# A change to a kernel

A Trainium2 kernel in raw Bass. Each change is traced through the code before it is run; then its result is given, and at the end why.

## The inputs

From the reference program:

~~~python
D_MODEL = 1024
BATCH = 1
SEQ = 2048
DEPTH = 1
CHUNK = 64
EPS = 1e-6
NEG = -1e30
A_HEADS = 8
A_KV_HEADS = 2
A_HEAD_DIM = 64
A_WINDOW = 128
A_WIN_CHUNKS = A_WINDOW // CHUNK
B_HEADS = 8
B_HEAD_DIM = 64
B_KV_RANK = 128
IDX_HEADS = 8
IDX_DIM = 64
TOPK_MAX = 256
Q_BLOCK = 128
REL_BUCKETS = 32
REL_MAX_DIST = 128
N_BIAS_HEADS = A_HEADS + B_HEADS
D_FF = ((-(-8 * D_MODEL // 3)) + 255) // 256 * 256
A_Q_W = A_HEADS * A_HEAD_DIM
A_KV_W = A_KV_HEADS * A_HEAD_DIM
B_Q_W = B_HEADS * B_HEAD_DIM
IDX_Q_W = IDX_HEADS * IDX_DIM
SPLITS = [A_Q_W, A_KV_W, A_KV_W, B_Q_W, B_KV_RANK, IDX_Q_W, IDX_DIM, IDX_HEADS, D_MODEL, D_MODEL]
D_IN = sum(SPLITS)
kernel_name = "hybrid_swa_sink_dsa_gated_trunk"
_drawn_inputs = setup_inputs
def setup_inputs(seed: int = 0) -> dict:
    key = jax.random.key(seed)
    ks = jax.random.split(key, 20)
    f32 = jnp.float32
    def nrm(k, shape, scale):
        return jax.random.normal(k, shape, f32) * scale
    def gain(k, shape):
        return 1.0 + 0.02 * jax.random.normal(k, shape, f32)
    return {
        "x": jax.random.normal(ks[0], (BATCH, SEQ, D_MODEL), f32),
        "norm1_g": gain(ks[1], (DEPTH, D_MODEL)),
        "w_in": nrm(ks[2], (DEPTH, D_MODEL, D_IN), D_MODEL ** -0.5),
        "rel_bias": nrm(ks[3], (REL_BUCKETS, N_BIAS_HEADS), 0.5),
        "sinks": nrm(ks[4], (DEPTH, A_HEADS), 0.5),
        "kv_norm_g": gain(ks[5], (DEPTH, B_KV_RANK)),
        "w_uk": nrm(ks[6], (DEPTH, B_KV_RANK, B_HEAD_DIM), B_KV_RANK ** -0.5),
        "w_uv": nrm(ks[7], (DEPTH, B_KV_RANK, B_HEAD_DIM), B_KV_RANK ** -0.5),
        "w_branch_a": nrm(ks[8], (DEPTH, A_Q_W, D_MODEL), A_Q_W ** -0.5),
        "w_branch_b": nrm(ks[9], (DEPTH, B_Q_W, D_MODEL), B_Q_W ** -0.5),
        "w_out": nrm(ks[10], (DEPTH, D_MODEL, D_MODEL), D_MODEL ** -0.5),
        "norm2_g": gain(ks[11], (DEPTH, D_MODEL)),
        "w_ffn_gate": nrm(ks[12], (DEPTH, D_MODEL, D_FF), D_MODEL ** -0.5),
        "w_ffn_up": nrm(ks[13], (DEPTH, D_MODEL, D_FF), D_MODEL ** -0.5),
        "w_ffn_down": nrm(ks[14], (DEPTH, D_FF, D_MODEL), D_FF ** -0.5),
        "norm_f_g": gain(ks[15], (D_MODEL,)),
    }
def setup_inputs(seed=0):
    import zlib
    import numpy as np
    out = dict(_drawn_inputs(seed))
    spreads = {}
    factors = {'norm1_g': 5.125, 'sinks': 8.0, 'kv_norm_g': 8.0, 'norm2_g': 3.851, 'norm_f_g': 2.862}
    for name, (base, spread) in spreads.items():
        noise = np.random.default_rng([zlib.crc32(name.encode()), seed]).standard_normal(out[name].shape)
        drawn = base * np.exp(spread * noise) if base else spread * noise
        out[name] = __import__('jax').numpy.asarray(drawn.astype(out[name].dtype))
    for name, factor in factors.items():
        out[name] = (out[name] * factor).astype(out[name].dtype)
    return out
~~~

## The kernel

This version passes the check below. Parts that the changes do not touch are left out, as marked.

~~~python
import numpy as np
import concourse.bass as bass
from concourse import mybir
from contextlib import ExitStack
P = 128
ROWS = 512
JT = ROWS // P
HEADS, HD = 8, 64
KVH = 2
NEG = -1e30
EPS = 1e-6
LOWEST = -3e38
# ... lines 13 to 20 left out
    def made(self, sem, key, by=1):
        self.now[sem.name] = self.now.get(sem.name, 0) + by
        self.seen[(sem.name, key)] = self.now[sem.name]
        return by
    def n(self, sem, key):
        return self.known.get((sem.name, key), 1)
def trunk_program(nc, io, known):
# ... lines 28 to 30 left out
    SEQ, D = x.shape[1], x.shape[2]
    DFF = io["w_ffn_gate"].shape[2]
    NB = SEQ // ROWS
    KT = D // P
# ... lines 35 to 40 left out
    n, made = C.n, C.made
    w_in = io["w_in"][0]
    COL = dict(aq=0, ak=512, av=640, bq=768, lat=1280, iq=1408, ikw=1920, gate=1992)
    with ExitStack() as ctx:
# ... lines 45 to 65 left out
        G1, G2 = (new(s, [P, KT], f32) for s in ("G1", "G2"))
# ... lines 67 to 92 left out
        HThi, HTlo = at("HThi", [P, KT, ROWS], f32r, r3), at("HTlo", [P, KT, ROWS], f32r, r3 + 16384)
# ... lines 94 to 122 left out
        OTB = at("OTB", [P, ET, ROWS], f32, r3)
        SCD = at("SCD", [P, JT, SEQ], f32, rX)
        EQD = at("EQD", [P, JT, 2 * SEQ], bf16, rX)
        CSD = at("CSD", [P, SEQ], f32, rX + 32768)
        MASK = at("MASK", [P, JT, SEQ], bf16, rK)
        OThi = [at(f"OThi{i}", [P, ET, ROWS], f32r, r1 + 16384 * i) for i in range(2)]
        OTlo = [at(f"OTlo{i}", [P, ET, ROWS], f32r, r1 + 8192 + 16384 * i) for i in range(2)]
        XH = at("XH", [P, JT, D], f32, r1)
        X1 = at("X1", [P, JT, D], f32, r1 + 16384)
        SL = at("SL", [P, 2, ROWS], f32, r1)
        SQJ = at("SQJ", [P, ROWS], bf16, rO)
        GFB = at("GFB", [P, D], f32, r3 + 12288)
        H2hi, H2lo = at("H2hi", [P, KT, ROWS], f32r, rQ), at("H2lo", [P, KT, ROWS], f32r, rM)
        GL = at("GL", [P, 2, 2, ROWS], f32, rM)
        M1 = at("M1", [P, 2, ROWS], f32, rM + 8192)
        MGhi, MGlo = at("MGhi", [P, KT, ROWS], f32r, r3), at("MGlo", [P, KT, ROWS], f32r, r3 + 16384)
        FFhi, FFlo = at("FFhi", [P, SLOTS, ROWS], f32r, r3), at("FFlo", [P, SLOTS, ROWS], f32r, r3 + 16384)
        BANK = [ctx.enter_context(nc.psum_tensor(f"BANK{i}", [P, ROWS], f32)) for i in range(4)]
        LP = [ctx.enter_context(nc.psum_tensor(f"LP{i}", [P, LGW], f32)) for i in range(2)]
        def sem(name):
            return ctx.enter_context(nc.semaphore(name))
        ident_in, const_in, ones_set = sem("ident_in"), sem("const_in"), sem("ones_set")
        ftab_ready, ftab_out, tab_in, taba_ready = (sem(s) for s in ("ftab_ready", "ftab_out", "tab_in", "taba_ready"))
        wu_hi, wu_ready = sem("wu_hi"), sem("wu_ready")
        w_in_sem = [sem(f"w_loaded{i}") for i in range(2)]
        w_hi, w_split = sem("w_hi"), sem("w_split")
        bank_full, logits_full, trans_full = sem("bank_full"), sem("logits_full"), sem("trans_full")
        x_in = [sem(f"x_in{j}") for j in range(JT)]
        xr_in = [sem(f"xr_in{j}") for j in range(JT)]
        ss_ready, x_scaled, sq_ready = sem("ss_ready"), sem("x_scaled"), sem("sq_ready")
        var_ready, std_ready, rinv_ready = sem("var_ready"), sem("std_ready"), sem("rinv_ready")
        h_ready, h_hi, h_split = sem("h_ready"), sem("h_hi"), sem("h_split")
        q_hi, q_ready = sem("q_hi"), sem("q_ready")
        k_hi, k_ready, kw_ready, iw_ready = sem("k_hi"), sem("k_ready"), sem("kw_ready"), sem("iw_ready")
        lat_ready, lat_norm, lat_hi, lat_split = sem("lat_ready"), sem("lat_norm"), sem("lat_hi"), sem("lat_split")
        v_hi, v_ready, vat_ready, carried = sem("v_hi"), sem("v_ready"), sem("vat_ready"), sem("carried")
        kat_ready = sem("kat_ready")
        q_out = [sem(f"q_out{i}") for i in range(2)]
        ak_out, va_out, kb_out, vb_out, sc_out = (sem(s) for s in ("ak_out", "va_out", "kb_out", "vb_out", "sc_out"))
        a_in, b_in, sc_in = sem("a_in"), sem("b_in"), sem("sc_in")
        relu_ready, score_added, score_ready = sem("relu_ready"), sem("score_added"), sem("score_ready")
        topk_step, dropped, mask_ready = sem("topk_step"), sem("dropped"), sem("mask_ready")
        threshold_set, tiles_counted = sem("threshold_set"), sem("tiles_counted")
        found_ready, tile_signed, big_set, root_loaded = sem("found_ready"), sem("tile_signed"), sem("big_set"), sem("root_loaded")
        gate_ready = sem("gate_ready")
        gate_out = [sem(f"gate_out{i}") for i in range(2)]
        gate_in = [[sem(f"gate_in{i}{s}") for s in "ab"] for i in range(2)]
        masked, negmax, probs, values_done = sem("masked"), sem("negmax"), sem("probs"), sem("values_done")
        x_copied, sink_ready, sums_whole = sem("x_copied"), sem("sink_ready"), sem("sums_whole")
        inverted, fold_set = sem("inverted"), sem("fold_set")
        pt_hi, pt_ready = sem("pt_hi"), sem("pt_ready")
        o_step, o_ready, ot_ready = sem("o_step"), sem("o_ready"), sem("ot_ready")
        oh_ready, os_ready = sem("oh_ready"), sem("os_ready")
        gated, merged, m_hi, m_split = sem("gated"), sem("merged"), sem("m_hi"), sem("m_split")
        silu_ready, ff_ready, ff_hi, ff_split = (sem(s) for s in ("silu_ready", "ff_ready", "ff_hi", "ff_split"))
        rows_added, rows_squared = sem("rows_added"), sem("rows_squared")
        rows_normed = [sem(f"rows_normed{i}") for i in range(2)]
        gf_in, y_ready = sem("gf_in"), sem("y_ready")
        out_done = [sem(f"out_done{j}") for j in range(JT)]
        LOW4 = [t[:, h * ROWS:(h + 1) * ROWS] for t in LP for h in range(2)]
        TP = [t.rearrange("p (e q) -> p e q", e=4) for t in BANK[1:4]]
        def bank(key):
            return BANK[C.known.get(("bank use", key), 0) % 4]
        def low_bank(key):
            return LOW4[C.known.get(("low use", key), 0) % 4]
        def rows_bank(stage, b, half, j):
            return (bank if half else low_bank)((*stage, b, half, j))
        def rows_job(stage, b, half, q, j):
            return (*stage, b, half, q) if j == JT - 1 else (*stage, b, half, q, j)
        def scores_bank(u, c):
            return low_bank(("lg", u)) if u[0:2] == (0, "b") else logits((u, c))
        def branch_bank(b, m, s):
            return (bank if m > 1 or s else low_bank)(("br", b, m, s))
        def logits(key):
            return LP[(n(logits_full, key) - 1) % 2]
        def trans(key):
            return TP[(n(trans_full, key) - 1) % 3]
        def weights(w, rows, c0, width=P):
            return w[rows[0] * P:(rows[-1] + 1) * P, c0:c0 + width].rearrange("(k p) c -> p k c", p=P)
        def proj_jobs(b, kind, tiles, width=P):
            return [((kind, b, m), weights(w_in, range(KT), COL[kind] + m * P, width)) for m in range(tiles)]
        def ffn_jobs(b, part):
            jobs = []
            for i in part:
                jobs.append((("fg", b, i), weights(io["w_ffn_gate"][0], range(KT), i * P)))
                jobs.append((("fu", b, i), weights(io["w_ffn_up"][0], range(KT), i * P)))
            return jobs + row_jobs(("fd", part[0]), b, io["w_ffn_down"][0], part)
        def row_jobs(stage, b, w, part):
            return [(rows_job(stage, b, half, q, JT - 1), weights(w, part[2 * q:2 * q + 2], half * ROWS, ROWS))
                    for half in range(D // ROWS) for q in range(len(part) // 2)]
        def projections(b):
            jobs = proj_jobs(b, "iq", ET) + proj_jobs(b, "ikw", 1, HD + HEADS) + proj_jobs(b, "lat", 1)
            jobs += proj_jobs(b, "av", 1) + proj_jobs(b, "ak", 1) + proj_jobs(b, "aq", ET) + proj_jobs(b, "bq", ET)
            return jobs + proj_jobs(b, "gate", 2 * KT)
        BRANCHES = [(m + i, s) for m in range(0, KT, 2) for s in range(2) for i in range(2)]
        def output_jobs(b):
            jobs = []
            for m in range(0, KT, 2):
                for s, w in enumerate(("w_branch_a", "w_branch_b")):
                    jobs.append((("br", b, m + 1, s), weights(io[w][0], range(ET), m * P, 2 * P)))
            jobs += row_jobs(("wo",), b, io["w_out"][0], range(KT))
# ... lines 224 to 228 left out
        SECOND += [("gate", m) for m in range(2 * KT)]
# ... lines 230 to 235 left out
        def units(b, kind):
            return [(b, kind, j, h) for j in range(JT) for h in range(0, HEADS, 4 if kind == "a" else 1)]
# ... lines 238 to 242 left out
        def chunks_of(u):
            b, kind, j, _ = u
            return [(0, LGW)] if kind == "a" else chunks(key_tiles(b, kind, j)[0] * P)
# ... lines 246 to 248 left out
        def pair_heads(b, kind, p):
            items = units(b, kind)
# ... lines 251 to 269 left out
        def mask_times(b):
            times = [first_at(b, "a", p) - 6 for p in range(PAIRS)]
            for p in range(PAIRS):
                steps = 2 * len(chunks_of(pair_heads(b, "b", p)[0][1]))
# ... lines 274 to 277 left out
        def score_times(b):
            times = [first_at(b, "a", p) - 9 for p in range(PAIRS)]
            masks, ring, k = mask_times(b)[PAIRS:], 2 if b else 4, 0
            for p in range(PAIRS):
                for _, u, _ in pair_heads(b, "b", p):
                    for c, w in chunks_of(u):
# ... lines 284 to 289 left out
        def exp_times(b):
            times = [first_at(b, "a", p) - 4 for p in range(PAIRS)]
            for p in range(PAIRS):
                i, count = first_at(b, "b", p), len(groups(b, "b", p))
                times += [i - (4 if count > 3 else 3), i - 2]
                if len(chunks_of(pair_heads(b, "b", p)[0][1])) > 1:
# ... lines 296 to 333 left out
        def _(sp):
# ... lines 335 to 344 left out
            def spill_queries(key):
# ... lines 346 to 349 left out
                sp.dma_start(io["qsp"]["ab".index(kind[0]), b, m], QS[r][:, :, :].bitcast(f32).rearrange("p s r -> p (s r)")
                             ).then_inc(q_out[r], 16)
            def spill(key):
                kind, b, m = key
                rows = slice(b * ROWS, (b + 1) * ROWS)
                if kind == "iq" and m == 0 and b + 1 < NB:
                    sp.wait_ge(bank_full, n(bank_full, ("xt", b, KT - 1)))
# ... lines 357 to 377 left out
                if kind == "gate" and m == 2 * KT - 1 and 0 < b < NB - 1:
# ... lines 379 to 401 left out
            def load_queries(b, kind, i):
                s, q = a_in if kind == "a" else b_in, QH[kind][:, 4 * i:4 * i + 4, :].bitcast(f32)
                made(s, (b, 3 + i), 16)
                sp.dma_start(q.rearrange("p (m s) r -> p m (s r)", s=2),
                             io["qsp"]["ab".index(kind), b, 2 * i:2 * i + 2].rearrange("m p c -> p m c")).then_inc(s, 16)
# ... lines 407 to 418 left out
            def first_attention(t):
                if t == 22:
                    load_tables()
                if t == 23:
                    sp.wait_ge(mask_ready, n(mask_ready, (0, JT - 1)))
                    sp.wait_ge(bank_full, n(bank_full, ("iwt", NB - 1)))
                    sp.wait_ge(va_out, n(va_out, NB - 1))
                    for i in range(3):
                        load_window(0, i)
                if t == 24:
                    sp.wait_ge(kb_out, n(kb_out, (NB - 1, 1)))
                    sp.wait_ge(vb_out, n(vb_out, NB - 1))
                    load_keys(0, 2)
                if t == 28:
                    sp.wait_ge(logits_full, n(logits_full, ("idx",) + score_units(NB - 1)[-1][0:4]))
                    load_queries(0, "a", 0)
                    load_queries(0, "a", 1)
                if t == 29:
                    load_keys(0, 0)
                    load_keys(0, 1)
                    spill_scores(NB - 1, 0)
                if t == 30:
                    spill_scores(NB - 1, 1)
                if t == 31:
                    spill_scores(NB - 1, 2)
                if t == 32:
                    spill_scores(NB - 1, 3)
                    load_queries(0, "b", 0)
                    load_queries(0, "b", 1)
            load_x(0)
            LAG, PROJ = 6, NB * len(projections(0))
            for i, (key, src) in enumerate(JOBS):
                k, width = src.shape[1], src.shape[2]
                if LAG <= i < PROJ:
                    spill(JOBS[i - LAG][0])
                if 10 <= i < 26:
                    write_table(i - 10)
                first_attention(i - PROJ + len(projections(NB - 1)))
                if i >= 2:
                    sp.wait_ge(w_split, i - 1)
                if width > P:
                    raw = WRAW[i % 2][:, :, :].rearrange("p (k s) c -> p k (s c)", k=k)
                else:
                    raw = WRAW[i % 2][:, 0:k, 0:width]
                sp.dma_start(raw, src).then_inc(w_in_sem[i % 2], 16)
                b = key[2] if key[0] == "fd" else key[1]
                LAST = PARTS[-1][0]
                if b + 1 < NB:
                    if key[0] == "br" and key[3] and key[2] < KT:
                        sp.wait_ge(bank_full, n(bank_full, ("br", b, 0, 0)))
                        load_scores(b + 1, key[2] // 2)
                    late = [(f, b, m) for m in (FT - 2, FT - 1) for f in ("fg", "fu")] + [("fd", LAST, b, 0, q) for q in range(2)]
                    if key in late:
                        k = late.index(key)
                        if k == 0:
                            sp.wait_ge(mask_ready, n(mask_ready, (b + 1, JT - 1)))
                        (load_window if k < 3 else load_keys)(b + 1, k % 3)
                    if key in (("fd", LAST, b, 0, 2), ("fd", LAST, b, 1, 0)):
                        sp.wait_ge(bank_full, n(bank_full, ("fu", b, FT - 1)))
# ... lines 478 to 483 stand in the diff
                    sp.dma_start(GFB[:, :], io["norm_f_g"].partition_broadcast(P)).then_inc(gf_in, 16)
                if key == ("fd", LAST, b, 1, len(PARTS[-1]) // 2 - 1):
                    for j in range(JT):
                        sp.wait_ge(y_ready, n(y_ready, (b, j)))
                        sp.dma_start(out[0, b * ROWS + j * P:b * ROWS + (j + 1) * P, :], X1[:, j, :]).then_inc(out_done[j], 16)
            for j in range(JT):
                sp.wait_ge(out_done[j], 16 * NB)
        @block.gpsimd
        def _(pool):
            def attend(b, first_job):
                def add_sink(i):
                    u = units(b, "a")[i]
                    h0 = u[3]
                    pool.wait_ge(masked, n(masked, (u, 0)))
                    nc.gpsimd.tensor_tensor(SN[:, i % 4, :], SINK[:, h0:h0 + 4], MX[:, i % 4, :], ALU.subtract
                                            ).then_inc(sink_ready, made(sink_ready, u))
                def whole_sums(kind, q):
                    j, hs = q // 2, slice(4 * (q % 2), 4 * (q % 2) + 4)
                    if kind == "b" and len(chunks_of(units(b, "b")[4 * q])) == 1:
                        return
                    last = (b, "a", 2 * q + 1) if kind == "a" else (units(b, "b")[4 * q + 3], 1)
                    pool.wait_ge(probs, n(probs, last))
                    nc.gpsimd.tensor_tensor(RS[:, j, hs], RS[:, j, hs], ES[:, j, hs], ALU.add
                                            ).then_inc(sums_whole, made(sums_whole, (b, kind, q)))
                if b == 0:
                    pool.wait_ge(ident_in, 16)
                    nc.gpsimd.tensor_tensor(FOLD[:, :], IDENT[:, 0:HD], IDENT[:, HD:P], ALU.add).then_inc(fold_set, 1)
                for i in range(FIRST, len(all_groups(b)) + AFTER):
                    for kind, q in QUADS:
                        if i == quad_end(b, kind, q):
                            whole_sums(kind, q)
                    for u in range(PAIRS // 2):
                        if i == first_at(b, "a", 2 * u + 1) - 6:
                            add_sink(u)
                    if i == first_at(b, "b", 0):
                        split(first_job)
                        split(first_job + 1)
            def split(i):
                src = JOBS[i][1]
                k, width = (src.shape[1], src.shape[2]) if src.shape[2] <= P else (SLOTS, P)
                raw = WRAW[i % 2][:, 0:k, 0:width]
                hi, lo = WHI[i % 2][:, 0:k, 0:width], WLO[i % 2][:, 0:k, 0:width]
                pool.wait_ge(w_in_sem[i % 2], 16 * (i // 2 + 1))
# ... lines 527 to 531 left out
            for i, (key, _) in enumerate(JOBS):
                if key[0] == "br" and key[2:] == (1, 0):
                    attend(key[1], i)
                if key[0] != "br" or key[2] > 1:
                    split(i)
        @block.tensor
        def _(pe):
# ... lines 539 to 572 left out
            def branch(b, m, s, beside=None):
# ... lines 574 to 576 left out
                for c in range(2):
                    dst = take("bank" if m or s else "low", *((m_split, (b, m + c)) if s else (gated, (b, m + c, s))),
                               ("br", b, m + c, s))
# ... lines 580 to 588 left out
                    last.then_inc(bank_full, made(bank_full, ("br", b, m + c, s)))
# ... lines 590 to 697 left out
            def attend(b):
                def queries_keys():
                    pe.wait_ge(a_in, n(a_in, (b, 4)))
                    for u in units(b, "a"):
# ... lines 702 to 704 left out
                        dst = take("logits", masked, (u, 0))
# ... lines 706 to 717 left out
                    for u in units(b, "b"):
# ... lines 719 to 721 left out
                        for c, w in chunks_of(u):
                            dst = take("logits", masked, (u, c)) if b else take("low", masked, (u, c), ("lg", u))
# ... lines 724 to 756 left out
                    for e, t in enumerate(groups(b, kind, p)[g]):
                        v = VA[:, first + t - b * JT + 1, p // 2 % 2, :] if kind == "a" else VB[:, t, :]
                        nc.tensor.matmul(dst, v, PThi[r][:, 2 * e:2 * e + 2, :].rearrange("p h q -> p (h q)"),
                                         start=(t == 0), stop=False, skip_group_check=True)
                        last = nc.tensor.matmul(dst, v, PTlo[r][:, 2 * e:2 * e + 2, :].rearrange("p h q -> p (h q)"),
                                                start=False, stop=(t == tiles - 1), skip_group_check=True)
                    last.then_inc(values_done, made(values_done, key))
                def turn_back(kind, q):
                    dst = take("trans", o_ready, (b, kind, q)).rearrange("p e q -> p (e q)")
                    pe.wait_ge(x_copied, n(x_copied, (b, kind, q)))
                    for h in range(4):
                        last = nc.tensor.matmul(dst[:, h * HD:(h + 1) * HD], XV[q % 2][:, h, :], FOLD[:, :], start=True, stop=True,
                                                skip_group_check=True)
                    last.then_inc(trans_full, made(trans_full, ("x", b, kind, q)))
                def out_transposes(kind, j):
                    dst = take("trans", ot_ready, (b, kind, j))
                    pe.wait_ge(o_ready, n(o_ready, (b, kind, 2 * j)))
                    pe.wait_ge(o_ready, n(o_ready, (b, kind, 2 * j + 1)))
                    for e in range(ET):
                        last = nc.tensor.transpose(dst[:, e, :], ON[j % 2][:, 2 * e:2 * e + 2, :].rearrange("p h d -> p (h d)"),
                                                   IDENT[:, :])
                    last.then_inc(trans_full, made(trans_full, ("on", b, kind, j)))
                seq = all_groups(b)
                scores = queries_keys()
                drained("low")
                for i in range(FIRST, -2):
                    for _ in range(due(score_times(b), i)):
                        next(scores)
                    yield
                drained("bank")
                pe.wait_ge(fold_set, 1)
                for i in range(-2, len(seq)):
                    if 0 <= i + 2 < len(seq):
                        transposes(*seq[i + 2])
                    for _ in range(due(score_times(b), i)):
                        next(scores)
                    if i >= 0:
                        values(*seq[i])
                    for kind, q in QUADS:
                        if i == quad_end(b, kind, q) + 1:
                            turn_back(kind, q)
                        if q % 2 and i == quad_end(b, kind, q) + 5:
                            out_transposes(kind, q // 2)
                drained("logits")
# ... lines 801 to 807 stand in the diff
                drained("trans")
            for b in range(NB):
                project(b)
            ahead = [iter(())]
            for b in range(NB):
                for _ in ahead[0] if b else attend(b):
                    pass
                for m in range(0, KT, 2):
                    for s in range(2):
                        if m or s:
                            branch(b, m, s)
                rows(("wo",), b, MGhi, MGlo, range(KT), m_split)
                def turn(tiles):
                    dst = [take("low", h_split, (b, 1, k), ("x2t", b, k)) for k in tiles]
                    for j in range(JT):
                        if tiles[0] == 0:
                            pe.wait_ge(rows_normed[j % 2], n(rows_normed[j % 2], (b, j)))
                        for d, k in zip(dst, tiles):
                            last = nc.tensor.transpose(d[:, j * P:(j + 1) * P], XH[:, j, k * P:(k + 1) * P], IDENT[:, :])
                            if j == JT - 1:
                                last.then_inc(bank_full, made(bank_full, ("x2t", b, k)))
                def turn_more(s):
                    if s < 4:
                        turn([s + 4])
                turn([0, 1, 2, 3])
                for part in PARTS:
                    for i in part:
                        if i == 0:
                            job(H2hi, H2lo, (silu_ready, (b, i)), ready=(h_split, (b, 1)), beside=turn_more)
                        else:
                            job(H2hi, H2lo, (silu_ready, (b, i)))
                        job(H2hi, H2lo, (ff_split, (b, i)))
                    if part is PARTS[-1] and b + 1 < NB:
                        ahead[0] = attend(b + 1)
                        rows(("fd", part[0]), b, FFhi, FFlo, part, ff_split, ahead[0])
                    else:
                        rows(("fd", part[0]), b, FFhi, FFlo, part, ff_split)
        @block.scalar
        def _(act):
            SCALE = HD ** -0.5
            def full(key):
                act.wait_ge(bank_full, n(bank_full, key))
                return bank(key)
            def root(which):
# ... lines 852 to 894 left out
            def attend(b):
                def exps():
# ... lines 897 to 909 left out
                        yield
                    for p in range(PAIRS):
                        heads = pair_heads(b, "b", p)
                        if p % 4 == 0:
                            act.wait_ge(o_ready, n(o_ready, (b, "a", p // 2 + 1)))
                        for s in range(len(chunks_of(heads[0][1]))):
                            for i, u, _ in heads:
                                _, _, j, h0 = u
                                c, cw = chunks_of(u)[s]
                                act.wait_ge(negmax, n(negmax, u))
                                lg, slot = LGB[b][i % LGRING[b]][:, c:c + cw], i % LGRING[b]
                                nc.scalar.activation(lg, lg, ACT.Exp, bias=NMB[:, slot, 0:1],
                                                     accum_out=(ES if s else RS)[:, j, h0:h0 + 1]).then_inc(probs, made(probs, (u, s)))
                                yield
                def x_copy(kind, q):
                    act.wait_ge(values_done, n(values_done, last_group(b, kind, 2 * q + 1)))
                    if QUADS.index((kind, q)) >= 2:
                        act.wait_ge(trans_full, n(trans_full, ("x", b) + QUADS[QUADS.index((kind, q)) - 2]))
                    nc.scalar.copy(XV[q % 2][:, :, :].rearrange("p h q -> p (h q)"), BANK[0][:, :]
                                   ).then_inc(x_copied, made(x_copied, (b, kind, q)))
                def out_copy(kind, j):
                    ot = OTA if kind == "a" else OTB
                    act.wait_ge(trans_full, n(trans_full, ("on", b, kind, j)))
                    nc.scalar.copy(ot[:, :, j * P:(j + 1) * P], trans(("on", b, kind, j))[:, :, :]
                                   ).then_inc(ot_ready, made(ot_ready, (b, kind, j)))
                seq = all_groups(b)
                probabilities_ = exps()
                free = 14 if b > 1 else 11
                for i in range(FIRST, len(seq) + AFTER):
                    if i == -2:
                        yield
                    if 0 <= i < len(seq):
                        key = (b,) + seq[i]
                        r, w = (n(pt_hi, key) - 1) % 3, 2 * len(groups(*key[0:3])[key[3]])
                        act.wait_ge(trans_full, n(trans_full, key))
                        if i >= 3:
                            act.wait_ge(values_done, n(values_done, (b,) + seq[i - 3]))
                        nc.scalar.copy(PThi[r][:, 0:w, :], trans(key)[:, 0:w, :]).then_inc(pt_hi, made(pt_hi, key))
                    for q in range(1, PAIRS // 2, 2):
                        for kind in KINDS:
                            if i == quad_end(b, kind, q) + 8:
                                out_copy(kind, q // 2)
                    for _ in range(due(exp_times(b), i)):
                        next(probabilities_)
# ... lines 954 to 975 stand in the diff
                for _, j, h, c, w in score_units(b):
                    key = (b, j, h, c)
                    g = n(relu_ready, key) - 1
                    if g >= 2:
                        act.wait_ge(score_added, g - 1)
                    act.wait_ge(logits_full, n(logits_full, ("idx",) + key))
                    nc.scalar.activation(RB[:, g % 2, 0:w], logits(("idx",) + key)[:, 0:w], ACT.Relu
                                         ).then_inc(relu_ready, made(relu_ready, key))
                    yield
            def counts(b):
                if len(searched(b)) > 2:
                    yield
                for it in range(STEPS):
                    act.wait_ge(threshold_set, first_step[b] + it + 1)
                    for j in search_halves(b)[1]:
                        w = width_of(b, j)
                        nc.scalar.activation(mask_of(b)[:, j, 0:w], found_at(b, j)[:, 0:w], ACT.Sign,
                                             bias=THR[:, j:j + 1].bitcast(f32), accum_out=CNT[:, j:j + 1]
                                             ).then_inc(tiles_counted, 1)
                    yield
                def signs(j):
                    w = width_of(b, j)
                    if j == searched(b)[0]:
                        act.wait_ge(found_ready, n(found_ready, b))
                    nc.scalar.activation(mask_of(b)[:, j, 0:w], found_at(b, j)[:, 0:w], ACT.Sign, bias=THR[:, j:j + 1].bitcast(f32),
                                         scale=-1.0, accum_out=CNT[:, j:j + 1]).then_inc(tile_signed, made(tile_signed, (b, j)))
                signs(searched(b)[0])
                yield
                for j in searched(b):
                    if j + 1 < JT:
                        signs(j + 1)
                    yield
                    w = width_of(b, j)
                    act.wait_ge(dropped, n(dropped, (b, j)))
                    nc.scalar.activation(mask_of(b)[:, j, 0:w], equal_at(b, j)[:, 0:w], ACT.Relu, bias=BIG[:, 0:1], scale=NEG
                                         ).then_inc(mask_ready, made(mask_ready, (b, j)))
                    yield
            pt_last = [None, None]
            act.wait_ge(big_set, 1)
            early = counts(0)
            def project(b):
                rows = slice(b * ROWS, (b + 1) * ROWS)
                for k in range(KT):
                    act.wait_ge(bank_full, n(bank_full, ("xt", b, k)))
# ... lines 1020 to 1032 left out
                for s, (kind, m) in enumerate(SECOND):
# ... lines 1034 to 1052 left out
                    elif kind == "gate":
                        bk = full(("gate", b, m))
                        g = b * KT + m // 2
# ... lines 1056 to 1059 left out
                        act.dma_start(io["gates"][b, m], GS[:, m % 2, :]).then_inc(gate_out[m % 2], 16)
# ... lines 1061 to 1087 left out
            for b in range(NB):
                if b == 0:
                    for r in range(2):
                        act.wait_ge(gate_out[r], 16 * NB * KT)
# ... lines 1092 to 1101 left out
                for m in range(KT):
                    act.wait_ge(merged, n(merged, (b, m)))
                    nc.scalar.copy(MGhi[:, m, :], branch_bank(b, m, 1)[:, :]).then_inc(m_hi, made(m_hi, (b, m)))
                    if m + 2 < KT:
                        load_gate(b, m + 2, 0)
                        load_gate(b, m + 2, 1)
                act.wait_ge(bank_full, n(bank_full, ("br", b, KT - 1, 1)))
# ... lines 1109 to 1143 left out
                for k in range(KT):
# ... lines 1145 to 1173 left out
        def _(dve):
# ... lines 1175 to 1292 left out
            def attend(b):
                def masks():
                    for p in range(PAIRS):
# ... lines 1296 to 1306 left out
                        if e0:
                            last.then_inc(masked, made(masked, (u, 0)))
                            dve.wait_ge(masked, n(masked, (u, 0)))
# ... lines 1310 to 1314 left out
                    for p in range(PAIRS):
# ... lines 1316 to 1323 left out
                        for i, u, _ in pair_heads(b, "b", p):
                            j, slot = u[2], i % LGRING[b]
                            for s, (c, cw) in enumerate(chunks_of(u)):
                                dve.wait_ge(logits_full, n(logits_full, (u, c)))
                                if s:
                                    dve.wait_ge(masked, n(masked, (u, 0)))
                                nc.vector.tensor_tensor_reduce(
                                    LGB[b][slot][:, c:c + cw], scores_bank(u, c)[:, 0:cw], mask_of(b)[:, j, c:c + cw], 1.0,
                                    MXB[:, slot, 0:1] if s else LOWEST, ALU.subtract, ALU.max, MXB[:, slot, s:s + 1]
                                    ).then_inc(masked, made(masked, (u, c)))
                                if s + 1 == len(chunks_of(u)):
                                    dve.wait_ge(masked, n(masked, (u, c)))
# ... lines 1336 to 1349 left out
                def invert(kind, q):
                    j, hs = q // 2, slice(4 * (q % 2), 4 * (q % 2) + 4)
                    if kind == "a" or len(chunks_of(units(b, "b")[4 * q])) > 1:
# ... lines 1353 to 1358 left out
                seq = all_groups(b)
                maxima = masks()
                free = 14 if b > 1 else 11
                for i in range(FIRST, len(seq) + AFTER):
                    if i == -2:
                        yield
                    if 0 <= i < len(seq):
                        key = (b,) + seq[i]
# ... lines 1367 to 1408 left out
            def project(b):
                for k in range(KT):
# ... lines 1411 to 1457 left out
                        dve.wait_ge(lat_hi, n(lat_hi, b))
                        nc.vector.tensor_tensor(LTlo[:, :], LT[:, :], LThi[:, :].bitcast(f32), ALU.subtract
                                                ).then_inc(lat_split, made(lat_split, b))
                    if s == KVSLOT:
                        bk = full(("kb", b))
                        dve.wait_ge(k_hi, n(k_hi, (b, "kb", 0)))
                        nc.vector.tensor_tensor(KBSlo[:, :], bk[:, :], KBShi[:, :].bitcast(f32), ALU.subtract
                                                ).then_inc(k_ready, made(k_ready, (b, "kb", 0)))
                        bk = full(("vb", b))
                        dve.wait_ge(v_hi, n(v_hi, (b, "vb", 0)))
                        nc.vector.tensor_tensor(VBS[:, :, HD:P], bk[:, 0:JT * HD].rearrange("p (j d) -> p j d", d=HD),
                                                VBS[:, :, 0:HD].bitcast(f32), ALU.subtract
                                                ).then_inc(v_ready, made(v_ready, (b, "vb", 0)))
                    for _ in range(score_share(b, s)):
                        next(todo)
                    if b + 1 < NB and s == 13:
                        scaled = scaled_rows(b + 1)
                        next(scaled)
                    if b + 1 < NB and 16 <= s <= 19:
                        next(scaled)
                    if b + 1 == NB and s == len(SECOND) - 2:
                        dve.wait_ge(tab_in, 32)
                        for h in range(HEADS):
                            nc.vector.tensor_tensor(TABA[:, h, :], TABA[:, h, :], BANDM[:, :], ALU.add).then_inc(taba_ready, 1)
            for _ in scaled_rows(0):
                pass
            dve.wait_ge(const_in, n(const_in, 9))
            dve.wait_ge(wu_hi, 2)
            nc.vector.tensor_tensor(WUKlo[:, :], WU[:, 0:2 * HD], WUKhi[:, :].bitcast(f32), ALU.subtract).then_inc(wu_ready, 1)
            nc.vector.tensor_tensor(WUVlo[:, :], WU[:, 2 * HD:3 * HD], WUVhi[:, :].bitcast(f32), ALU.subtract
                                    ).then_inc(wu_ready, 1)
            for b in range(NB):
                project(b)
            for _ in early:
                pass
            for b in range(NB):
                if b == 0:
                    dve.wait_ge(sc_out, n(sc_out, (NB - 1, JT - 1)))
                    dve.wait_ge(taba_ready, HEADS)
                    ahead = [attend(0)]
                for _ in ahead[0]:
                    pass
                found = search(b + 1) if b + 1 < NB else iter(())
                def look(phase, part=None, at_=0):
                    for _ in range(search_slots(phase, part, at_)):
                        next(found, None)
                for m, s in BRANCHES:
                    dve.wait_ge(gate_in[m % 2][s], n(gate_in[m % 2][s], (b, m)))
                    dve.wait_ge(bank_full, n(bank_full, ("br", b, m, s)))
                    bk = branch_bank(b, m, s)
                    if s == 0:
                        if m >= 2:
                            dve.wait_ge(merged, n(merged, (b, m - 2)))
                        nc.vector.tensor_tensor(M1[:, m % 2, :], bk[:, :], GL[:, m % 2, s, :], ALU.mult
                                                ).then_inc(gated, made(gated, (b, m, s)))
                        continue
                    nc.vector.tensor_tensor(bk[:, :], bk[:, :], GL[:, m % 2, s, :], ALU.mult).then_inc(gated, made(gated, (b, m, s)))
                    dve.wait_ge(gated, n(gated, (b, m, s)))
                    nc.vector.tensor_tensor(bk[:, :], bk[:, :], M1[:, m % 2, :], ALU.add).then_inc(merged, made(merged, (b, m)))
                    dve.wait_ge(m_hi, n(m_hi, (b, m)))
                    nc.vector.tensor_tensor(MGlo[:, m, :], bk[:, :], MGhi[:, m, :].bitcast(f32), ALU.subtract
                                            ).then_inc(m_split, made(m_split, (b, m)))
                def add_row(stage, before, half, q, j):
                    dve.wait_ge(bank_full, n(bank_full, rows_job(stage, b, half, q, j)))
                    if before is None:
                        dve.wait_ge(xr_in[j], n(xr_in[j], b))
                    else:
                        dve.wait_ge(rows_added, n(rows_added, (b, before, half, j)))
                    c = X1[:, j, half * ROWS:(half + 1) * ROWS]
                    nc.vector.tensor_tensor(c, rows_bank(stage, b, half, j)[:, :], c, ALU.add
                                            ).then_inc(rows_added, made(rows_added, (b, stage, half, j)))
                def half_mean(stage, which):
                    dve.wait_ge(rows_squared, n(rows_squared, (b, stage, 0, JT - 1)))
                    nc.vector.tensor_scalar(SQC[:, :], SQA[:, :], 1.0 / D, EPS, ALU.mult, ALU.add
                                            ).then_inc(var_ready, made(var_ready, (b, which)))
                def inverse(which, j):
                    dve.wait_ge(std_ready, n(std_ready, (b, which, j)))
                    nc.vector.reciprocal(SS[:, j:j + 1], SS[:, j:j + 1]).then_inc(rinv_ready, made(rinv_ready, (b, which, j)))
                look("wo")
                for j in range(JT):
                    add_row(("wo",), None, 0, KT // 2 - 1, j)
                look("wo")
                half_mean(("wo",), 1)
                for j in range(JT + 1):
                    if j < JT:
                        add_row(("wo",), None, 1, KT // 2 - 1, j)
                    if j:
                        inverse(1, j - 1)
                        if j % 2:
                            dve.wait_ge(rinv_ready, n(rinv_ready, (b, 1, j - 1)))
                            nc.vector.tensor_scalar(XH[:, j - 1, :], X1[:, j - 1, :], SS[:, j - 1:j], None, ALU.mult
                                                    ).then_inc(rows_normed[0], made(rows_normed[0], (b, j - 1)))
                for k in range(KT):
                    dve.wait_ge(h_hi, n(h_hi, (b, 1, k)))
# ... lines 1552 to 1611 left out
def build(nc, shapes, known):
    f32 = mybir.dt.float32
    io = {name: nc.dram_tensor(f"in_{name}", shape, f32, kind="ExternalInput").ap() for name, shape in shapes.items()}
    io["out"] = nc.dram_tensor("out_0", shapes["x"], f32, kind="ExternalOutput").ap()
    io["ft"] = nc.dram_tensor("ft", (2 * HEADS, P, FTW), f32).ap()
    seq, d = shapes["x"][1:]
    blocks, tiles = seq // ROWS, seq // P
    io["gates"] = nc.dram_tensor("gates", (blocks, 2 * d // P, P, ROWS), f32).ap()
    io["qsp"] = nc.dram_tensor("qsp", (2, blocks, HEADS // 2, P, 2 * ROWS), f32).ap()
    io["akd"] = nc.dram_tensor("akd", (2, P, KVH, seq), f32).ap()
    io["vad"] = nc.dram_tensor("vad", (P, tiles, KVH * P), f32).ap()
    io["kbd"] = nc.dram_tensor("kbd", (2, P, seq), f32).ap()
    io["vbd"] = nc.dram_tensor("vbd", (P, tiles, P), f32).ap()
    io["scd"] = nc.dram_tensor("scd", (blocks, JT, P, seq), f32).ap()
# ... lines 1626 to 1637 left out
~~~

## The check

Each version is built for the chip and then run in the instruction-level simulator with its race detector on. The run must end, and the outputs must be finite and agree with the reference within bounds. A version can fail by a data race, a semaphore race, a deadlock, NaN or inf, wrong values, a read of memory that it has not written, or a refusal by the build. The simulator fills memory that was never written with NaN and refuses most reads of bytes that still belong to an earlier tile.

## Change 1, to the kernel above

~~~diff
--- before.py
+++ after.py
@@ -478,6 +478,12 @@
                         load_queries(b + 1, "a", key[3])
                     if key in (("fd", LAST, b, 1, 1), ("fd", LAST, b, 1, 2)):
                         load_queries(b + 1, "b", key[4] - 1)
+                if key == ("br", b, 3, 0):
+                    sp.wait_ge(masked, n(masked, (units(b, "b")[-1], chunks_of(units(b, "b")[-1])[-1][0])))
+                    for m in range(2):
+                        for s in range(2):
+                            made(gate_in[m][s], (b, m), 16)
+                            sp.dma_start(GL[:, m, s, :], io["gates"][b, s * KT + m]).then_inc(gate_in[m][s], 16)
                 if key == ("fg", b, LAST + 2):
                     sp.wait_ge(bank_full, n(bank_full, rows_job(("fd", PARTS[-2][0]), b, 1, len(PARTS[-2]) // 2 - 1, JT - 1)))
                     made(gf_in, b, 16)
@@ -801,7 +807,7 @@
                 def tail(s):
                     if s == 1:
                         turn_back("b", PAIRS // 2 - 1)
-                    if s == 6:
+                    if s == 4:
                         out_transposes("b", JT - 1)
                 branch(b, 0, 0, tail)
                 drained("values")
@@ -954,22 +960,14 @@
                     for kind, q in QUADS:
                         if i == quad_end(b, kind, q) + 2:
                             x_copy(kind, q)
-                    if i == len(seq) - 2:
-                        load_gates(b)
                     e = i - end_at(b, "b", free) - 1
                     if 0 <= e < ET:
                         act.wait_ge(trans_full, n(trans_full, last_group(b, "b", free)))
                         split_head(b, 0, e)
             def load_gate(b, m, s):
-                if m >= 2:
-                    act.wait_ge(gated, n(gated, (b, m - 2, s)))
+                act.wait_ge(gated, n(gated, (b, m - 2, s)))
                 act.dma_start(GL[:, m % 2, s, :], io["gates"][b, s * KT + m]).then_inc(gate_in[m % 2][s], 16)
                 made(gate_in[m % 2][s], (b, m), 16)
-            def load_gates(b):
-                act.wait_ge(masked, n(masked, (units(b, "b")[-1], chunks_of(units(b, "b")[-1])[-1][0])))
-                for m in range(2):
-                    for s in range(2):
-                        load_gate(b, m, s)
             def split_head(b, s, e):
                 nc.scalar.copy(OThi[s][:, e, :], (OTA, OTB)[s][:, e, :]).then_inc(oh_ready, made(oh_ready, (b, s, e)))
             def relus(b):
~~~

### Trace

1. The diff, hunk by hunk.
 - SP hunk: at job key `("br", b, 3, 0)`, SP waits on `masked` of the last b unit, then issues four DMAs from `io["gates"]` into `GL[:, m, s, :]` for m, s in 0..1. Each calls `made(gate_in[m][s], (b, m), 16)` and increments that semaphore by 16.
 - TensorE hunk: in `tail`, `out_transposes("b", JT - 1)` moves from s == 6 to s == 4. It touches a `TP` bank, `ON` and `trans_full`.
 - ScalarE hunk: the call `load_gates(b)` at `i == len(seq) - 2` goes, and so does the function. `load_gate` loses its `if m >= 2`; it still loads m >= 2 from the ScalarE queue and still calls `made` on the same four semaphores.

2. Is the new SP point reached, and do the needed loads precede it? With 1024 columns, `projections` gives 4+1+1+1+1+4+4+16 = 32 jobs per block. `first_attention(t)` has its last loads at t = 32, which is job `("br", 0, 1, 0)`. Key `("br", 0, 3, 0)` is t = 34, so the queries, keys and windows of block 0 are already issued. For later blocks they are issued beside the `fg`, `fu` and `fd` jobs of block b-1, which come earlier too. SP first needs `sp.wait_ge(w_split, i - 1)`, the split of `("br", b, 1, 0)`. GpSimd reaches that split inside its attend, at `first_at(b, "b", 0)`. For b < 3, SP also waited at `("br", b, 1, 1)` for `bank_full` of `("br", b, 0, 0)`, which needs no gate. Nothing in that chain waits on a gate load, so SP gets through.

3. Do the DRAM gates exist when SP reads them? ScalarE writes them, and its wait `act.wait_ge(gate_out[r], 16 * NB * KT)` at b == 0 stands ahead of its attention work. SP has no such wait of its own. It waits on `masked` of the last of 32 b units, though, and the `LGB` slots of that ring are reused. A later unit can overwrite a slot only after the ScalarE `Exp` on it, which follows the gate_out wait. The slot wait is in lines left out (1316 to 1323), so this order is indirect; the printed lines show no fault in it.

4. Does `GL` at rM lose protection by leaving the ScalarE queue? The explicit `masked` wait moved with the loads. What was lost is the program order behind the ScalarE instructions up to `len(seq) - 2`. The other tenants of rM are partly in lines left out; among the printed ones, `H2lo` and `M1` of block b-1 are finished long before. No printed access fails here.

5. The TensorE hunk: `turn_back("b", 7)` still runs at s == 1, and the transposes at s == 4 wait on `o_ready` for both quads 6 and 7. That needs VectorE after `trans_full` of the turn-back, issued three slots earlier. The order of `take("trans", ...)` calls is the same, and the branch writes a low bank rather than one of `BANK[1:4]`. This hunk only changes when TensorE stalls.

6. Do the expected counts of `gate_in` still match? The recorder is
 `self.now[sem.name] = self.now.get(sem.name, 0) + by` and `self.seen[(sem.name, key)] = self.now[sem.name]`.
 A key's value is thus the running total in the order in which Python calls `made`. Each engine's program is a whole function under its own block decorator: SP first, then GpSimd, TensorE, ScalarE and VectorE. All calls of SP therefore precede all calls of ScalarE.
 Before the change, ScalarE alone called `made`, and totals on gate_in[0][0] ran in execution order: (0,0)=16, (0,2)=32, (0,4)=48, (0,6)=64, (1,0)=80.
 After it, with NB = 2048/512 = 4, SP's function records (0,0)=16, (1,0)=32, (2,0)=48, (3,0)=64. Then ScalarE's function records (0,2)=80, (0,4)=96, (0,6)=112, and later (1,2)=128. If the functions were traced in another engine order, SP's and ScalarE's calls would still be grouped by engine, and not by block.

7. Run it. VectorE walks `BRANCHES`: (0,0), (1,0), (0,1), (1,1), (2,0). The first four wait for 16 on the four semaphores. SP's four loads of block 0 supply exactly that, as a DMA completes with the full 16, so they pass. ScalarE then calls `load_gate(0, 2, 0)`: its wait for `gated` of (0,0) is satisfied, and the load brings gate_in[0][0] to 32.
 VectorE at (2,0) executes `dve.wait_ge(gate_in[m % 2][s], n(gate_in[m % 2][s], (b, m)))`, with the recorded value 80. The semaphore holds 32.

8. Can anything else lift it to 80? `load_gate(0, 4, 0)` waits for `gated` of (0, 2, 0), which VectorE increments only after the stuck wait. SP's next contribution is at `("br", 1, 3, 0)`, whose weight jobs lie behind the rest of block 0's output and FFN jobs. Those need `w_split`, hence weights consumed by TensorE, whose `rows(("wo",), ...)` needs `m_split`, again from VectorE. Even that one load would only give 48. The wait at 80 is never met.

9. Might the mixed increments be a semaphore race earlier? Up to the stall, the only second increment on gate_in[0][0] is ScalarE's, issued after `gated` (0,0,0), which itself follows VectorE's wait for 16. The increment from the other queue is therefore ordered behind that wait, and the first four waits have a single source. The suspicion closes.

10. Weighing: the indirect orders of steps 3 and 4 are only possible weak points, and the printed lines give no failure there. The count of step 6 is certain on every schedule: VectorE waits for 80 while the semaphore stops at 32, in block 0 at m = 2. The operands are legal and the build has no stated reason to refuse. The forecast is a hang.

Verdict before the run: it deadlocks (chance of passing: 4 in 100).

### Result

The version deadlocked.

~~~text
DeadlockException: Deadlock detected!
simulate(): machine quiescent with 8 timeline(s) still parked — deadlock:
  Core 0: DVE waits for ACT, ACT waits for DVE.
  Core 0: DVE is stuck at I-29750 (EventSemaphore, just before kernel.py:1509): gate_in0a (Sem173) is 32 and must be >= 80. ACT I-25111 (DMACopy, kernel.py:969) would add 16, but comes 1 instruction after I-25109, where ACT is stuck; 13 more instructions would add to it.
  Core 0: ACT is stuck at I-25109 (TensorCopy, kernel.py:1102): merged (Sem194) is 2 and must be >= 3. DVE I-29760 (TensorTensor, kernel.py:1514) would add 1, but comes 6 instructions after I-29750, where DVE is stuck; 29 more instructions would add to it.
  Core 0: PE is stuck at I-9313 (EventSemaphore, just before kernel.py:559): gated (Sem193) is 4 and must be >= 5. DVE I-29751 (TensorTensor, kernel.py:1509) would add 1, but comes 1 instruction after I-29750, where DVE is stuck; 59 more instructions would add to it.
  Core 0: SP is stuck at I-692 (DMACopy, kernel.py:463): w_split (Sem112) is 134 and must be >= 135. PL I-2153 (TensorTensor, kernel.py:537) would add 1, but comes 1 instruction after I-2151, where PL is stuck; 321 more instructions would add to it.
  Core 0: PL is stuck at I-2151 (TensorScalarPtr, kernel.py:535): bank_full (Sem113) is 186 and must be >= 188. PE I-9325 (Matmult, kernel.py:561) would add 1, but comes 12 instructions after I-9313, where PE is stuck; 479 more instructions would add to it.
~~~

## Trying a fix

Steps 6 to 8 found this: VectorE's wait for (0, 2, 0) asks `gate_in0a` for 80, as SP's four `made` calls precede ScalarE's, while the semaphore stands at 32. The repair must supply the execution-order total; `made` cannot, so the one wait must compute it.

~~~diff
--- before.py
+++ after.py
@@ -1501,5 +1501,5 @@
                         next(found, None)
                 for m, s in BRANCHES:
-                    dve.wait_ge(gate_in[m % 2][s], n(gate_in[m % 2][s], (b, m)))
+                    dve.wait_ge(gate_in[m % 2][s], 16 * (b * KT // 2 + m // 2 + 1))
                     dve.wait_ge(bank_full, n(bank_full, ("br", b, m, s)))
                     bk = branch_bank(b, m, s)
~~~

Each semaphore gets four loads per block, so the waits become 16, 32, 48, 64, then 80 for (1, 0). SP's increment for the next block follows its wait on `masked`, which VectorE reaches after the gate waits of the block before, so no count is taken early. What remains is a hidden race: the DRAM gates read by SP, or a tenant of `rM`, whose order rests on lines left out. Success is the likelier outcome. Chance of passing: 80 in 100.

The patched version passed the check.

The pass confirms the computed waits; the patched version was not run on a chip. The patch cures the fault, adds no order and keeps every hunk; no hunk was tested alone. "`made` cannot, so the one wait must compute it" is too strong: `made` would give right totals on a semaphore that one engine alone records. The `made` calls on `gate_in` still record unordered totals, which no printed line reads; they could go.

## Why change 1 failed

A recorded wait value is the execution-order total only where the increments that Python has recorded on the semaphore up to the key amount to those that run up to it. It is enough that the order of the `made` calls is the order of the increments. The rule comes from the code's recorder. Before the change ScalarE alone recorded and issued the `gate_in` loads, so both orders agreed. The value stands in the program, so a chip would hang too (not run); the Trainium skill's page on debugging hangs lists unsatisfiable semaphore waits as a cause.

The trace in hindsight. The cause was right. Step 6 decided it by recounting `made` in tracing order, and steps 7 and 8 hold too: the reported counts are those of four finished branch products in block 0.

Steps 3 and 4 rested partly on left-out lines, and step 6 on each engine's function being traced whole, which the message bears out. The patched version keeps SP's four loads at `("br", b, 3, 0)` behind the `masked` wait, without a `gate_out` wait there, and the transposes at `s == 4`. Its pass settles those doubts for the simulator only. The trace named no second fault, and none showed.

To carry over. When a DMA moves to another engine's queue but keeps a semaphore that the old engine still increments, recount the recorded totals in tracing order and compare them with the increments that can have run by each wait.
